# A change to a kernel

A Trainium2 kernel in raw Bass. Each change is traced through the code before it is run; then its result is given, and at the end why.

## The inputs

From the reference program:

~~~python
D_MODEL = 1024
BATCH = 1
SEQ = 1024
DEPTH = 2
DEC_BATCH = 8
DEC_SEQ = 8
PAST_LEN = 4096
PAGE_SIZE = 128
N_META = 16
W_A = D_MODEL // 4
W_B = D_MODEL // 4
W_C = D_MODEL // 2
D_MIX = W_A + W_B + W_C
H_A = 4
BW_A = W_A // H_A
CONV_W = 4
LRU_C = 8.0
HD_B = 64
H_B = W_B // HD_B
LORA_W = 32
LORA_A = 32
GN_EPS = 64e-5
H_C = 8
V_DIM = W_C // H_C
NOPE_DIM = 64
ROPE_DIM = 32
Q_RANK = D_MODEL // 4
KV_RANK = D_MODEL // 4
ROPE_THETA = 10000.0
Q_BLOCK = 128
ATTN_SCALE = (NOPE_DIM + ROPE_DIM) ** -0.5
DN_ALPHA = (2 * DEPTH) ** 0.25
DN_BETA = (8 * DEPTH) ** -0.25
_SEG = (W_A, W_A, W_B, W_B, Q_RANK, KV_RANK, ROPE_DIM, W_C)
D_IN = sum(_SEG)
SPLIT_IDX = tuple(int(i) for i in np.cumsum(_SEG)[:-1])
F32 = jnp.float32
NEG_INF = -1e30
kernel_name = 'hymba_rglru_rwkv7_mla_step'
~~~

The reference program's inputs, by name, type and shape:

~~~text
x_prompt: float32 [1, 1024, 1024]
x_sample: float32 [8, 8, 1024]
cache_ckv: float32 [2, 320, 128, 256]
cache_krope: float32 [2, 320, 128, 32]
state_conv: float32 [2, 8, 3, 256]
state_lru: float32 [2, 8, 256]
state_shift: float32 [2, 8, 256]
state_wkv: float32 [2, 8, 4, 64, 64]
page_table: int32 [8, 32]
meta_tokens: float32 [16, 1024]
w_in: float32 [2, 1024, 2080]
conv_w: float32 [2, 4, 256]
conv_b: float32 [2, 256]
lru_wr: float32 [2, 4, 64, 64]
lru_br: float32 [2, 256]
lru_wi: float32 [2, 4, 64, 64]
lru_bi: float32 [2, 256]
lru_lambda: float32 [2, 256]
rk_mix: float32 [2, 5, 256]
rk_wr: float32 [2, 256, 256]
rk_wk: float32 [2, 256, 256]
rk_wv: float32 [2, 256, 256]
rk_w0: float32 [2, 256]
rk_w1: float32 [2, 256, 32]
rk_w2: float32 [2, 32, 256]
rk_a0: float32 [2, 256]
rk_a1: float32 [2, 256, 32]
rk_a2: float32 [2, 32, 256]
rk_kk: float32 [2, 256]
rk_ka: float32 [2, 256]
rk_rk: float32 [2, 4, 64]
rk_gn_g: float32 [2, 256]
rk_gn_b: float32 [2, 256]
q_norm: float32 [2, 256]
kv_norm: float32 [2, 256]
w_uq: float32 [2, 256, 768]
w_uk: float32 [2, 256, 8, 64]
w_uv: float32 [2, 256, 8, 64]
w_out: float32 [2, 1024, 1024]
ln_g: float32 [2, 1024]
ln_b: float32 [2, 1024]
~~~

## The kernel

This version passes the check below. Parts that the changes do not touch are left out, as marked.

~~~python
from contextlib import ExitStack
import numpy as np
import concourse.bass as bass
from concourse import mybir
F32 = mybir.dt.float32
I32 = mybir.dt.int32
U32 = mybir.dt.uint32
ALU = mybir.AluOpType
ACT = mybir.ActivationFunctionType
AX = mybir.AxisListType.X
P = 128
DEPTH = 2
# ... lines 13 to 18 left out
T = TP + NS
# ... lines 20 to 22 left out
WA = 256
# ... lines 24 to 29 left out
R = 256
# ... lines 31 to 48 left out
for _n, _w in (("conv_w", 2 * CW), ("conv_b", 2), ("br", 2), ("bi", 2), ("lam", 2), ("mix", 10),
# ... lines 50 to 55 left out
C_ROPE = C_SQ
C_ROW = C_ROPE + T
C_NEW = C_ROW + RT
C_EPS = C_NEW + 2 * TS
# ... lines 60 to 62 left out
def constants():
# ... lines 64 to 87 left out
    c[:, C_ROW:C_ROW + RT] = held.reshape(RT, P).T
# ... lines 89 to 97 left out
def carve(work, *shapes):
    at, out = 0, []
    for shape in shapes:
        n = int(np.prod(shape))
# ... lines 102 to 115 left out
def at(work, start, *shape):
    return carve(work[:, start:start + int(np.prod(shape))], shape)[0]
# ... lines 118 to 128 left out
def decoder(nc, consts, xT, x_tok, w_z, lru_w, pf, prow, lnrow, sconv, slru, sshift,
# ... lines 130 to 132 left out
    with ctx:
# ... lines 134 to 153 left out
        m.psum = ctx.enter_context(nc.psum_tensor("psum", [P, 8, 512], F32))
        m.bank = [m.psum[:, i, :] for i in range(8)]
        m.const = sb("const_sb", [P, C_N])
# ... lines 157 to 176 left out
        with nc.Block() as block:
            @block.sync
            def _(sp):
# ... lines 180 to 184 left out
                sp.dma_start(m.const[:, :], m.consts).then_inc(m.s_const, 16)
# ... lines 186 to 197 left out
Z_JOBS = [("z", 0), ("z", 1), ("z", 2), ("z", 3), ("gate", 0), ("gate", 1), ("tanh", 0), ("exp", 0),
          ("z", 4), ("z", 5), ("norm", 0), ("z", 6), ("z", 7), ("norm", 1), ("root", 0)] + \
         [("z", i) for i in range(8, len(Z_TILES))]
AUX_AT = {("gate", 0): 0, ("gate", 1): 6, ("norm", 0): 12, ("norm", 1): 15}
def project_block(nc, m):
    sem, layer, const = m.sem, m.layer, m.const
# ... lines 204 to 226 left out
    xc, r_sb, i_sb, th, slru, lam, c8, hend, shift, shend = carve(
# ... lines 228 to 236 left out
    one = const[:, C_ONE * P:(C_ONE + 1) * P]
# ... lines 238 to 242 left out
    with nc.Block() as block:
        @block.sync
        def _(sp):
# ... lines 246 to 273 left out
            sp.dma_start(rw.rkw, m.rk_w[layer]).then_inc(m.s_ld, 16)
# ... lines 275 to 297 left out
        def _(pe):
# ... lines 299 to 304 left out
            for job, i in Z_JOBS:
# ... lines 306 to 325 left out
                if job == "gate":
# ... lines 327 to 333 left out
                if job == "norm":
# ... lines 335 to 343 left out
        def _(act):
# ... lines 345 to 347 left out
            nc.scalar.activation(lam[:, 1, :], lam[:, 0, :], ACT.Exp, scale=-1.0).then_inc(s_lam, 1)
            act.wait_ge(s_c8, 1)
            nc.scalar.activation(lam[:, 3, :], lam[:, 2, :], ACT.Ln).then_inc(s_lam, 1)
            for job, i in Z_JOBS:
                name = Z_TILES[i]
                if job == "z":
# ... lines 354 to 356 left out
                    for n in range(NG):
# ... lines 358 to 363 left out
                        elif name == "kr":
                            last = nc.scalar.copy(kr[64:P, span(n)], bank[n][64:P, 0:G])
                        elif name[:-1] in sq:
                            if name == "ckv1" and n == 0:
                                act.wait_ge(s_kr, 1)
                            nc.scalar.copy({"cq": cq, "ckv": ckv}[name[:-1]][:, b, span(n)], src)
                            last = nc.scalar.activation(sq[name[:-1]][:, b, span(n)], src, ACT.Square)
                        else:
                            to, off, smpl = (ua, CX, ua_s[b][:, :, CX:CX + TS]) if name[:2] == "ua" else \
                                            (ub, 1, ub_s[b][:, :, 0:TS])
                            last = nc.scalar.copy(to[:, b, off + n * G:off + n * G + w], src[:, 0:w])
                            if n == 2:
                                last = nc.scalar.copy(smpl, src[:, GP:G].rearrange("p (s t) -> p s t", s=NB))
                    last.then_inc(s_ze, 1)
                if job == "gate":
                    for n in range(6):
                        act.wait_ge(s_aux, AUX_AT[job, i] + n + 1)
                        nc.scalar.activation((r_sb, i_sb)[n // 3][:, i, span(n % 3)], aux[n % 2][:, 0:G],
                                             ACT.Sigmoid, bias=par(m, ("br", "bi")[n // 3], i)).then_inc(s_auxe, 1)
                if job == "tanh":
                    act.wait_ge(s_c8, 6)
                    act.wait_ge(s_auxe, 12)
                    for b in range(2):
                        nc.scalar.activation(th[:, b, :], r_sb[:, b, :], ACT.Tanh,
                                             scale=c8[:, 1, b:b + 1]).then_inc(s_tanh, 1)
                if job == "exp":
                    act.wait_ge(s_tanh, 2)
                    for b in range(2):
                        nc.scalar.activation(r_sb[:, b, :], r_sb[:, b, :], ACT.Exp,
                                             scale=c8[:, 0, b:b + 1]).then_inc(s_exp, 1)
# ... lines 394 to 397 left out
                if job == "norm":
                    for n in range(NG):
# ... lines 400 to 403 left out
                        nc.scalar.activation(root[:, k % 2, :], aux[(AUX_AT[job, i] + n) % 2][:, 0:G], ACT.Sqrt,
                                             scale=1.0 / R, bias=const[:, C_EPS:C_EPS + 1]).then_inc(s_auxe, 1)
        @block.vector
        def _(dve):
# ... lines 408 to 423 left out
            dve.wait_ge(s_c8, 3)
            nc.vector.tensor_tensor(lam[:, 7, :], lam[:, 5, :], lam[:, 6, :], ALU.add).then_inc(s_c8, 1)
            dve.wait_ge(s_c8, 4)
            nc.vector.tensor_scalar(c8[:, 0, :], lam[:, 7, :], -LRU_C, None, ALU.mult).then_inc(s_c8, 1)
            nc.vector.tensor_scalar(c8[:, 1, :], lam[:, 7, :], LRU_C, None, ALU.mult).then_inc(s_c8, 1)
            for b in range(2):
                dve.wait_ge(s_ze, b + 1)
                for tap in range(CW):
                    w = par(m, "conv_w", 2 * tap + b)
                    for out, src in ((xc[:, b, 0:TP], ua[:, b, tap:tap + TP]),
                                     (smp(xc[:, b, :]), ua_s[b][:, :, tap:tap + TS])):
                        if tap == 0:
                            ins = nc.vector.tensor_scalar(out, src, w, par(m, "conv_b", b), ALU.mult, ALU.add)
                        else:
                            ins = nc.vector.scalar_tensor_tensor(out, src, w, out, ALU.mult, ALU.add)
                    if tap < CW - 1:
                        link(ins)
                ins.then_inc(s_xc, 1)
            dve.wait_ge(s_ze, 3)
            if layer == 0:
                dve.wait_ge(m.s_const, 48)
                nc.vector.tensor_scalar(m.pages[:, :], m.pages_in[:, :], float(PAGE // KEYS),
                                        const[:, C_EPS + 2:C_EPS + 3], ALU.mult, ALU.add)
            link(nc.vector.tensor_tensor(kr[64:P, :], kr[64:P, :], const[64:P, C_ROPE:C_ROPE + T], ALU.mult))
            link(nc.vector.tensor_copy(mixed[64:96, 5, :], kr[96:P, :]))
            nc.vector.tensor_tensor(kr[64:96, :], kr[64:96, :], mixed[64:96, 5, :], ALU.add).then_inc(s_kr, 1)
            for b in range(2):
                dve.wait_ge(s_exp, b + 1)
                link(nc.vector.tensor_tensor(mixed[:, 6 + b, :], r_sb[:, b, :], r_sb[:, b, :], ALU.mult))
                nc.vector.scalar_tensor_tensor(th[:, b, :], mixed[:, 6 + b, :], 1.0, th[:, b, :], ALU.add,
                                               ALU.mult).then_inc(s_m2, 1)
                link(nc.vector.tensor_tensor(i_sb[:, b, :], i_sb[:, b, :], xc[:, b, :], ALU.mult))
            def normalise(i):
                x, gain = (ckv, "kvn") if i == 0 else (cq, "qn")
                for n in range(NG):
                    k = NG * i + n
                    dve.wait_ge(s_auxe, AUX_AT["norm", i] + n + 1)
                    link(nc.vector.reciprocal(root[:, k % 2, :], root[:, k % 2, :]))
                    for b in range(2):
                        last = nc.vector.scalar_tensor_tensor(x[:, b, span(n)], x[:, b, span(n)],
                                                              par(m, gain, b), root[:, k % 2, :], ALU.mult, ALU.mult)
                    last.then_inc(s_root, 1)
            normalise(0)
            normalise(1)
            for b in range(2):
                dve.wait_ge(s_mult, b + 1)
                a, bb = r_sb[:, b, :], i_sb[:, b, :]
                nc.vector.memset(th[:, b, 0:1], 1.0)
                link(nc.vector.memset(a[:, 0:1], 0.0))
                link(nc.vector.tensor_tensor(bb, bb, th[:, b, :], ALU.mult))
                first = smp(a)[:, :, 0:1]
                sl = slru[:, b, :].rearrange("p (s o) -> p s o", o=1)
                link(nc.vector.tensor_tensor(sl, sl, first, ALU.mult))
                nc.vector.tensor_tensor(smp(bb)[:, :, 0:1], smp(bb)[:, :, 0:1], sl, ALU.add)
                link(nc.vector.memset(first, 0.0))
                link(nc.vector.tensor_tensor_scan(xc[:, b, :], a, bb, 0.0, ALU.mult, ALU.add))
                nc.vector.tensor_copy(hend[:, b, 0:1], xc[:, b, TP - 1:TP])
                nc.vector.tensor_copy(hend[:, b, 1:1 + NB].rearrange("p (s o) -> p s o", o=1),
                                      smp(xc[:, b, :])[:, :, TS - 1:TS]).then_inc(s_h, 1)
            for b in range(2):
                dve.wait_ge(s_ze, Z_TILES.index("g0") + b + 1)
# ... lines 485 to 501 stand in the diff
def rwkv_weights(m):
    w = Memory()
    w.rkw, w.w1, w.w2 = carve(m.work[:, X_AT + DK * T:], (2, 3, WA), (2, 2 * LORA), (2, WA))
    w.prow, w.s_in = carve(m.work[:, W_AT[1] + 8 * Z_COLS - 8 * Z_AT[Z_LOADS[-2]]:W_AT[0]], (7, WA), (NB, 2, HD))
    return w
def rwkv_block(nc, m):
    sem, layer, const = m.sem, m.layer, m.const
    s_ld = m.s_ld
    m.s_wq, m.s_wk, m.s_wuv = sem("s_wq"), sem("s_wk"), sem("s_wuv")
    s_fold = sem("s_fold")
    s_gnt = sem("s_gnt")
    s_mix = sem("s_mix")
    s_lo1 = sem("s_lo1")
    s_lo1e = sem("s_lo1e")
    s_rkv = sem("s_rkv")
    s_rkve = sem("s_rkve")
    s_lo2 = sem("s_lo2")
    s_lo2e = sem("s_lo2e")
    s_sg = sem("s_sg")
    s_kk = sem("s_kk")
    s_cum = sem("s_cum")
    s_p = sem("s_p2")
    s_sq = sem("s_sq2")
    s_ss = sem("s_ss")
    s_rn = sem("s_rn")
    s_keys = sem("s_keys")
    s_hat = sem("s_hat")
    s_fl = sem("s_fl")
    s_fle = sem("s_fle")
    s_bon = sem("s_bon")
    s_bv = sem("s_bv")
    s_pe = {k: sem("s_pe_" + k) for k in SOLVE}
    s_x = sem("s_x")
    s_pow = {k: sem("s_pow_" + k) for k in ("n2", "n4", "n8")}
    s_turn = {k: sem("s_turn_" + k) for k in ("n2", "n4", "z3")}
    s_akv = sem("s_akv")
    s_z = sem("s_z2")
    s_mid = sem("s_mid")
    s_wu = sem("s_wu")
    s_wte = sem("s_wte")
    s_rd = sem("s_rd")
    s_u = sem("s_u")
    s_wr = sem("s_wr")
    s_state = sem("s_state")
    s_o2 = sem("s_o2")
    s_ob = sem("s_ob")
    s_var = sem("s_var2")
    s_gr = sem("s_gr")
    s_nb = sem("s_nb")
    s_xh = sem("s_xh")
    s_on = sem("s_on")
    s_of = sem("s_of")
    s_ofe = sem("s_ofe")
    s_dve = sem("s_dve2")
    s_sto = sem("s_sto2")
    rw = rwkv_weights(m)
    rkw, w1, w2, prow, s_in = rw.rkw, rw.w1, rw.w2, rw.prow, rw.s_in
    (wl, s_out, s_run, gnb, rest, du, xm, tw, r_sb, k_sb, v_sb, wa, sg, logd, dec, kk, sqj, ss,
     bbkm, rk, sc4, na, btkt, rt, bk, bv, pc, net, nd, z, n2, n2t, n4, n4t, n8, zt, mid, wu, wt, u, ob, stats,
     mv, nb, xh, on) = carve(
        m.work[:, 0:X_AT + DK * T], (2, 2, 2 * LORA), (1 + NB, 2, HD), (2, 2, HD),
        (2,), (10,), (2, P), (3, 2, P), (2, P), (WA,), (WA,), (3, WA), (2 * WA,), (WA,), (WA,), (4, WA), (WA,), (WA,),
        (2, H_B), (2, WA), (WA,), (H_B,), (2, 2, WA), (2, WA), (WA,), (3, 2, WA), (3, WA),
        (3, 2, P // CH), (H_B, CH), (H_B, CH), (5, H_B, CH), *([(H_B, CH)] * 7), (2, 2, 2 * P), (2, 2 * P),
        (2, P), (WA,), (H_B, 6), (H_B, 4), (H_B,), (WA,), (WA,))
    fm, X = carve(m.work[:, X_AT + DK * T + 2262:], (2, 2, 4 * P), (2, H_B, P))
    ident = const[:, 0:P]
    LOGD = 0.5 * float(np.exp(-0.5))
    C4 = P // CH
    def sqc(n):
        return const[:, n * P:(n + 1) * P]
    mask_x = sqc(C_MX)
    mask_e = const[:, C_ME * P:C_ME * P + CH]
    ident_c = const[:, C_ME * P + CH:C_ME * P + 2 * CH]
    def heads(x):
        return x.rearrange("p (h j) -> p h j", h=H_B)
    def per_head(x):
        return x.rearrange("p (h o) -> p h o", o=1).to_broadcast([P, H_B, HD])
    def flat(x):
        return x.rearrange("p a b -> p (a b)")
    def four(x):
        return x.rearrange("p (o n) -> p o n", o=1).to_broadcast([P, H_B, CH])
    def prm(n):
        return prow[:, n, :]
    def head(hf, p):
        return slice((2 * hf + p) * HD, (2 * hf + p + 1) * HD)
    def rows(c):
        return slice(CH * c, CH * (c + 1))
    NP_CH = -(-TP // CH)
    def chunk(t, c):
        return t * C4 + c if t < RT_P else NP_CH + (t - RT_P) * C4 + c
    def steps(t):
        if t >= RT_P:
            return [range(C4)]
        return [range(c, c + 1) for c in range(C4) if chunk(t, c) < NP_CH]
    def steps_to(t):
        return sum(len(steps(i)) for i in range(t))
    def state_in(q):
        return s_run[:, q % 2] if q < NP_CH else s_in[:, q - NP_CH]
    def state_out(q):
        return s_run[:, (q + 1) % 2] if q < NP_CH - 1 else s_out[:, q - NP_CH + 1]
    def run(stages):
        for stage, t, k in RWKV_ORDER:
            if stage in stages:
                stages[stage](t, k)
    N_LD = 16 * 6
    with nc.Block() as block:
        @block.sync
        def _(sp):
            pw = prompt_weights(m)
            for k in range(2):
                sp.dma_start(pw.wuq[:, k], m.wuq[layer, :, k].rearrange("p (h n) -> p h n", h=H_C)).then_inc(m.s_wq, 16)
            sp.dma_start(pw.wuk, m.wuk[layer]).then_inc(m.s_wk, 16)
            sp.dma_start(pw.wuv, m.wuv[layer]).then_inc(m.s_wuv, 16)
            sp.wait_ge(s_state, steps_to(RT) + 1)
            sp.dma_start(m.o_wkv[layer], s_out).then_inc(s_sto, 16)
            sp.wait_ge(s_sto, 16)
        @block.gpsimd
        def _(pool):
            half = const[:, C_EPS + 1:C_EPS + 2].to_broadcast([P, H_B])
            def keys_norm(t, _):
                pool.wait_ge(s_ss, t + 1)
                nc.gpsimd.tensor_tensor(ss[:, 1, :], ss[:, 0, :], half, ALU.pow).then_inc(s_rn, 1)
            def norm(t, _):
                pool.wait_ge(s_var, t + 1)
                nc.gpsimd.tensor_tensor(mv[:, :, 3], mv[:, :, 2], half, ALU.pow).then_inc(s_gr, 1)
            run({"keys_norm": keys_norm, "norm": norm})
        @block.tensor
        def _(pe):
            bank = m.bank
            def low(t, _):
                pe.wait_ge(s_fold, 1)
                if t >= 1:
                    pe.wait_ge(s_fle, 2 * t)
                for n in range(2):
                    for k in range(2):
                        last = nc.tensor.matmul(bank[7][0:2 * LORA, 0:P], wl[:, n, k, :],
# ... lines 639 to 652 stand in the diff
                for i in range(2):
                    last = nc.tensor.matmul(bank[7][:, i * WA:(i + 1) * WA], tw[0:LORA + 1, i, :], w2[0:LORA + 1, i, :],
                                            start=True, stop=True)
# ... lines 656 to 662 stand in the diff
                for k in range(2):
                    last = nc.tensor.matmul(bank[3][:, WA + 4 * k:WA + 4 * k + 4], logd[:, k * P:(k + 1) * P],
                                            sqc(C_B32)[:, 0:P:CH], start=True, stop=True)
                last.then_inc(s_cum, 1)
            def flip(t, _):
                pe.wait_ge(s_keys, t + 1)
                if t >= 3:
                    pe.wait_ge(s_ofe, t - 2)
                for hf in range(2):
                    for i, x in enumerate((na[:, t % 2, 0], rt, btkt[:, 0], btkt[:, 1])):
                        last = nc.tensor.transpose(bank[(7, 2)[hf]][:, i * P:(i + 1) * P], x[:, hf * P:(hf + 1) * P],
                                                   ident)
                    last.then_inc(s_fl, 1)
            def prod(t, _):
                pe.wait_ge(s_fle, 2 * t + 2)
                for hf in range(2):
                    for i in range(2):
                        for c in range(C4):
                            for p in range(2):
                                f = fm[64 * p:64 * p + 64, t % 2, hf]
                                at = hf * P + i * 2 * CH
                                last = nc.tensor.matmul(
                                    bank[2 + p][rows(c), at:at + 2 * CH],
                                    f[:, (2 + i) * P + CH * c:(2 + i) * P + CH * (c + 1)],
                                    f[:, 0:2 * P].rearrange("p (e n) -> p e n", e=2)[:, :, rows(c)],
                                    start=True, stop=True)
                last.then_inc(s_pe["prod"], 1)
            def small(t, bank_, lhs, rhs):
                for g in range(H_B):
                    for c in range(C4):
                        last = nc.tensor.matmul(bank_[rows(c), g * CH:(g + 1) * CH], lhs[rows(c), g, 0:CH],
                                                rhs[rows(c), g, 0:CH], start=True, stop=True)
                return last
            def squares(t, _):
                pe.wait_ge(s_x, 3 * t + 2)
                if t >= 1:
                    pe.wait_ge(s_wu, t)
                    pe.wait_ge(s_wte, t)
                small(t, bank[5], X[:, t % 2], nd).then_inc(s_pe["n2"], 1)
                for hf in range(2):
                    for p in range(2):
                        for c in range(C4):
                            last = nc.tensor.matmul(bank[6][rows(c), head(hf, p)],
                                                    X[rows(c), t % 2, 2 * p + hf, 2 * CH:3 * CH],
                                                    v_sb[rows(c), t % 3, head(hf, p)], start=True, stop=True)
                last.then_inc(s_pe["n2"], 1)
            def z1(t, _):
                pe.wait_ge(s_turn["n2"], t + 1)
                pe.wait_ge(s_pow["n2"], t + 1)
                small(t, bank[5], n2t, n2).then_inc(s_pe["z1"], 1)
                pe.wait_ge(s_x, 3 * t + 3)
                pe.wait_ge(s_akv, t + 1)
                small(t, bank[6], n2, z[:, 0]).then_inc(s_pe["z1"], 1)
            def z2(t, _):
                pe.wait_ge(s_turn["n4"], t + 1)
                pe.wait_ge(s_pow["n4"], t + 1)
                small(t, bank[5], n4t, n4).then_inc(s_pe["z2"], 1)
                pe.wait_ge(s_z, 4 * t + 1)
                small(t, bank[6], n4, z[:, 1]).then_inc(s_pe["z2"], 1)
            def z3(t, _):
                pe.wait_ge(s_pow["n8"], t + 1)
                pe.wait_ge(s_z, 4 * t + 2)
                small(t, bank[6], n8, z[:, 2]).then_inc(s_pe["z3"], 1)
            def middle(t, _):
                pe.wait_ge(s_turn["z3"], t + 1)
                pe.wait_ge(s_x, 3 * t + 1)
                small(t, bank[5], net, zt).then_inc(s_pe["mid"], 1)
            def zf(t, _):
                pe.wait_ge(s_mid, t + 1)
                pe.wait_ge(s_z, 4 * t + 3)
                small(t, bank[6], mid, z[:, 3]).then_inc(s_pe["zf"], 1)
# ... lines 734 to 747 left out
            def read(t, k):
# ... lines 749 to 757 left out
                    state = state_in(chunk(t, c))
                    for hf in range(2):
                        for p in range(2):
                            r = slice(64 * p, 64 * p + 64)
                            nc.tensor.matmul(bank[p][rows(c), hf * HD:(hf + 1) * HD], wt[r, t % 2, hf * P + CH * c:
                                                                                        hf * P + CH * (c + 1)],
                                             state[r, hf, :], start=hf == 0, stop=True, skip_group_check=True)
                            last = nc.tensor.matmul(bank[p][rows(c), P + hf * HD:P + (hf + 1) * HD],
                                                    fm[r, t % 2, hf, P + CH * c:P + CH * (c + 1)],
                                                    state[r, hf, :], start=False, stop=False,
                                                    skip_group_check=True)
                            if hf == 1 and c == steps(t)[k][-1]:
                                last.then_inc(s_rd, 1)
            def write(t, k):
                if k >= len(steps(t)):
                    return
                n = steps_to(t) + k
                pe.wait_ge(s_u, n + 1)
                pe.wait_ge(s_hat, t + 1)
                if n >= 1:
                    pe.wait_ge(s_state, n + 1)
                for i, c in enumerate(steps(t)[k]):
                    if i >= 1:
                        pe.wait_ge(s_wr, chunk(t, c))
                    for hf in range(2):
                        for p in range(2):
                            out = bank[4][64 * p:64 * p + 64, i * P + hf * HD:i * P + (hf + 1) * HD]
                            nc.tensor.matmul(out, bk[rows(c), t % 3, 0, head(hf, p)],
                                             u[rows(c), hf, p * HD:(p + 1) * HD], start=True, stop=False)
                            last = nc.tensor.matmul(out, bk[rows(c), t % 3, 1, head(hf, p)],
                                                    v_sb[rows(c), t % 3, head(hf, p)], start=False, stop=True)
                    last.then_inc(s_wr, 1)
            def out(t, _):
                pe.wait_ge(s_u, steps_to(t + 1))
                for hf in range(2):
                    for i in range(2):
                        for p in range(2):
                            for c in [c for g in steps(t) for c in g]:
                                x = u[rows(c), hf, p * HD:(p + 1) * HD] if i == 0 else \
                                    v_sb[rows(c), t % 3, head(hf, p)]
                                last = nc.tensor.matmul(bank[p][rows(c), P + hf * HD:P + (hf + 1) * HD],
                                                        X[rows(c), t % 2, 2 * p + hf, (2 * i + 1) * CH:(2 * i + 2) * CH],
                                                        x, start=False, stop=i == 1, skip_group_check=True)
                last.then_inc(s_o2, 1)
            def gate(t, _):
                pe.wait_ge(s_on, t + 1)
                pe.wait_ge(s_lo2e, min(t + 4, RT))
                for k in range(2):
                    last = nc.tensor.transpose(bank[7][:, k * P:(k + 1) * P], on[:, k * P:(k + 1) * P], ident)
                last.then_inc(s_of, 1)
            pe.wait_ge(s_ld, N_LD)
            for k in range(2):
                last = nc.tensor.transpose(bank[4][:, k * P:(k + 1) * P], prow[:, 6, k * P:(k + 1) * P], ident)
            last.then_inc(s_gnt, 1)
            run({"low": low, "proj": proj, "lora": lora, "sums": sums, "flip": flip, "prod": prod, "n2": squares,
                 "z1": z1, "z2": z2, "z3": z3, "mid": middle, "zf": zf, "wu": wus, "wt": wts, "read": read,
                 "write": write, "out": out, "gate": gate})
        @block.scalar
        def _(act):
            bank = m.bank
            def low(t, _):
# ... lines 819 to 833 stand in the diff
                    act.wait_ge(s_sg, t)
                nc.scalar.activation(wa, bank[7], ACT.Tanh, scale=0.5).then_inc(s_lo2e, 1)
            def sums(t, _):
                act.wait_ge(s_kk, t + 1)
                for h in range(H_B):
                    last = nc.scalar.activation(heads(sqj)[:, h], heads(kk)[:, h], ACT.Square,
                                                accum_out=ss[:, 0, h:h + 1])
                last.then_inc(s_sq, 1)
                act.wait_ge(s_cum, t + 1)
                if t >= 1:
                    act.wait_ge(s_hat, t)
                for i, (src, sign) in enumerate(((bank[2][:, 0:WA], -1.0), (bank[2][:, 0:WA], 1.0),
                                                 (bank[2][:, WA:2 * WA], -1.0), (bank[3][:, 0:WA], -1.0))):
                    nc.scalar.activation(dec[:, i, :], src, ACT.Exp, scale=sign * LOGD)
                nc.scalar.activation(pc[:, t % 3], bank[3][:, WA:WA + 8].rearrange("p (k c) -> p k c", k=2), ACT.Exp,
                                     scale=-LOGD).then_inc(s_p, 1)
            def flip(t, _):
                for hf in range(2):
                    act.wait_ge(s_fl, 2 * t + hf + 1)
                    if t >= 2 and hf == 0:
                        act.wait_ge(s_rd, 2 * steps_to(t - 1))
                    nc.scalar.copy(fm[:, t % 2, hf, :], bank[(7, 2)[hf]]).then_inc(s_fle, 1)
            def bonus_(t, _):
                act.wait_ge(s_bon, t + 1)
                if t >= 3:
                    act.wait_ge(s_on, t - 2)
                for h in range(H_B):
                    last = nc.scalar.activation(heads(bv[:, t % 3])[:, h], heads(v_sb[:, t % 3])[:, h], ACT.Copy,
                                                scale=sc4[:, h:h + 1])
                last.then_inc(s_bv, 1)
            def take(name, after, to, done):
                def stage(t, _):
                    act.wait_ge(s_pe[name], after(t))
                    nc.scalar.copy(flat(to), bank[5][:, 0:P]).then_inc(done, 1)
                return stage
            first_of_two = lambda t: 2 * t + 1
            def squares(t, _):
                act.wait_ge(s_pe["n2"], 2 * t + 1)
                nc.scalar.copy(flat(n2), bank[5][:, 0:P]).then_inc(s_pow["n2"], 1)
                act.wait_ge(s_pe["n2"], 2 * t + 2)
                nc.scalar.copy(na[:, t % 2, 1], bank[6][:, 0:WA]).then_inc(s_akv, 1)
            def wus(t, _):
                act.wait_ge(s_pe["wu"], t + 1)
                if t >= 2:
                    act.wait_ge(s_u, steps_to(t - 1))
                nc.scalar.copy(flat(wu[:, t % 2]), bank[5]).then_inc(s_wu, 1)
            def wts(t, _):
                act.wait_ge(s_pe["wt"], t + 1)
                if t >= 2:
                    act.wait_ge(s_rd, 2 * steps_to(t - 1))
                nc.scalar.copy(wt[:, t % 2], bank[6][:, 0:WA]).then_inc(s_wte, 1)
            def out(t, _):
                act.wait_ge(s_o2, t + 1)
                if t >= 1:
                    act.wait_ge(s_var, t)
                nc.scalar.copy(ob.rearrange("p (f b j) -> p b f j", f=2, b=2),
                               m.psum[:, 0:2, P:2 * P].rearrange("p b (f j) -> p b f j", f=2)).then_inc(s_ob, 1)
            def centre(t, _):
                act.wait_ge(s_nb, t + 1)
                if t >= 1:
                    act.wait_ge(s_on, t)
                for h in range(H_B):
                    last = nc.scalar.activation(heads(xh)[:, h], heads(ob)[:, h], ACT.Identity, scale=mv[:, h, 3:4],
                                                bias=nb[:, h:h + 1])
                last.then_inc(s_xh, 1)
            act.wait_ge(s_ld, N_LD)
            run({"low": low, "proj": proj, "lora": lora, "sums": sums, "flip": flip, "bonus": bonus_, "n2": squares,
                 "z1": take("z1", first_of_two, n4, s_pow["n4"]), "z2": take("z2", first_of_two, n8, s_pow["n8"]),
                 "mid": take("mid", lambda t: t + 1, mid, s_mid), "wu": wus, "wt": wts, "out": out, "centre": centre})
        @block.vector
        def _(dve):
            bank = m.bank
            chain, mark = [0], [0]
            def link(ins):
                chain[0] += 1
                ins.then_inc(s_dve, 1)
                dve.wait_ge(s_dve, chain[0])
            def note(ins):
                chain[0] += 1
                ins.then_inc(s_dve, 1)
                mark[0] = chain[0]
            def noted():
                dve.wait_ge(s_dve, mark[0])
            def gain(i, k):
                a = PF["mix"][0] + 2 * i + k
                return m.pfs[:, a:a + 1]
            def mix(t, _):
                c = t * P
# ... lines 922 to 928 stand in the diff
                                                              ALU.mult, ALU.add)
                last.then_inc(s_mix, 1)
            def decay(t, _):
                dve.wait_ge(s_lo2e, t + 1)
                if t >= 1:
# ... lines 934 to 940 stand in the diff
            def keys_norm(t, _):
                dve.wait_ge(s_sg, t + 1)
                note(nc.vector.scalar_tensor_tensor(bbkm[:, 1], sg, -1.0, prm(3), ALU.add, ALU.mult))
                dve.wait_ge(s_sq, t + 1)
                nc.vector.tensor_scalar(ss[:, 0, :], ss[:, 0, :], 1e-24, None, ALU.max).then_inc(s_ss, 1)
                noted()
                note(nc.vector.scalar_tensor_tensor(bbkm[:, 1], bbkm[:, 1], 1.0, k_sb, ALU.add, ALU.mult))
            def unit(t, _):
                dve.wait_ge(s_rn, t + 1)
                dve.wait_ge(s_kk, t + 1)
                link(nc.vector.tensor_tensor(heads(kk), heads(kk), per_head(ss[:, 1, :]), ALU.mult))
                note(nc.vector.tensor_tensor(bbkm[:, 0], kk, sg, ALU.mult))
            def twice(x):
                return x.rearrange("p (o n) -> p o n", o=1).to_broadcast([P, 2, WA])
            def keys_decay(t, _):
                dve.wait_ge(s_p, t + 1)
                if t >= 1:
                    dve.wait_ge(s_fl, 2 * t)
                if t >= 2:
                    dve.wait_ge(s_pe["wu"], t - 1)
                nc.vector.scalar_tensor_tensor(na[:, t % 2, 0], kk, -1.0, dec[:, 2], ALU.mult, ALU.mult)
                nc.vector.tensor_tensor(rt, r_sb, dec[:, 0], ALU.mult)
                noted()
                nc.vector.tensor_tensor(btkt, bbkm, twice(dec[:, 1]), ALU.mult).then_inc(s_keys, 1)
                if t >= 3:
                    dve.wait_ge(s_wr, chunk(t - 2, 0))
                nc.vector.tensor_tensor(bk[:, t % 3], bbkm, twice(dec[:, 3]), ALU.mult).then_inc(s_hat, 1)
            def bonus_(t, _):
                link(nc.vector.tensor_tensor(rk, r_sb, bbkm[:, 1], ALU.mult))
                link(nc.vector.tensor_tensor(rk, rk, prm(4), ALU.mult))
                if t >= 1:
                    dve.wait_ge(s_bv, t)
                nc.vector.tensor_reduce(sc4, heads(rk), AX, ALU.add).then_inc(s_bon, 1)
            def prod(t, _):
                dve.wait_ge(s_pe["prod"], t + 1)
                if t >= 2:
                    dve.wait_ge(s_o2, t - 1)
                both = m.psum[:, 2:4, 0:2 * P].rearrange("p b (f n) -> p b f n", f=2)
                note(nc.vector.tensor_tensor(X[:, t % 2].rearrange("p (b f) n -> p b f n", b=2), both,
                                             mask_x.rearrange("p (a o n) -> p a o n", a=1, o=1)
                                             .to_broadcast([P, 2, 2, P]), ALU.mult))
                if t >= 1:
                    dve.wait_ge(s_pe["mid"], t)
                nc.vector.tensor_tensor(net.rearrange("p (b f) n -> p b f n", b=2), both[:, :, :, 0:CH],
                                        mask_e.rearrange("p (a o n) -> p a o n", a=1, o=1)
                                        .to_broadcast([P, 2, 2, CH]), ALU.mult).then_inc(s_x, 1)
                noted()
                nc.vector.transpose(flat(nd), X[:, t % 2, :, 0:CH]).then_inc(s_x, 1)
                nc.vector.tensor_tensor(z[:, 0], X[:, t % 2, :, 0:CH], four(ident_c), ALU.add).then_inc(s_x, 1)
            def turned(to, src, done):
                nc.vector.transpose(flat(to), flat(src)).then_inc(done, 1)
            def add(zi, name, k):
                dve.wait_ge(s_pe[name], k)
                src = bank[6][:, 0:P].rearrange("p (g n) -> p g n", g=H_B)
                nc.vector.tensor_tensor(z[:, zi + 1], z[:, zi], src, ALU.add).then_inc(s_z, 1)
            def squares(t, _):
                dve.wait_ge(s_pow["n2"], t + 1)
                turned(n2t, n2, s_turn["n2"])
            def z1(t, _):
                dve.wait_ge(s_x, 3 * t + 3)
                dve.wait_ge(s_pow["n4"], t + 1)
                turned(n4t, n4, s_turn["n4"])
                add(0, "z1", 2 * t + 2)
# ... lines 1004 to 1006 left out
            def z3(t, _):
                dve.wait_ge(s_z, 4 * t + 2)
                add(2, "z3", t + 1)
                dve.wait_ge(s_z, 4 * t + 3)
                turned(zt, z[:, 3], s_turn["z3"])
            def zf(t, _):
                add(3, "zf", t + 1)
            def read(t, k):
# ... lines 1015 to 1022 left out
            def write(t, k):
# ... lines 1024 to 1042 left out
            def norm(t, _):
# ... lines 1044 to 1051 left out
            def centre(t, _):
# ... lines 1053 to 1062 left out
            def gate(t, _):
# ... lines 1064 to 1078 left out
            a = PF["mix"][0]
# ... lines 1080 to 1089 left out
            run({"mix": mix, "decay": decay, "keys_norm": keys_norm, "unit": unit, "keys_decay": keys_decay,
                 "bonus": bonus_, "prod": prod, "n2": squares, "z1": z1, "z2": z2, "z3": z3, "zf": zf, "read": read,
                 "write": write, "norm": norm, "centre": centre, "finish": finish, "gate": gate})
# ... lines 1093 to 1109 left out
for _p in range(PAIRS):
# ... lines 1111 to 1116 left out
    if _p >= 1:
        PIECES += [(_s + 2, 0, "rt", _p - 1, 0), (_s + 2, 1, "norm", _p - 1, 0), (_s + 3, 0, "norm", _p - 1, 1)]
PIECES += [(FIRST[PAIRS - 1] + 3, 1, "turn8", 0, 0), (N_STEP, 1, "rt", PAIRS - 1, 0),
           (N_STEP + 1, 0, "norm", PAIRS - 1, 1), (N_STEP + 1, 1, "norm", PAIRS - 1, 0)]
# ... lines 1121 to 1124 left out
ON_DVE = [sum(1 for x in JOBS[:j] if x[0] in ("q", "norm", "turn8")) for j in range(len(JOBS) + 1)]
# ... lines 1126 to 1129 left out
def prompt_block(nc, m):
    sem, layer, const = m.sem, m.layer, m.const
# ... lines 1132 to 1160 left out
    ident = const[:, 0:P]
    mask8 = const[:, C_M8:C_M8 + LAST]
# ... lines 1163 to 1179 left out
    with nc.Block() as block:
# ... lines 1181 to 1198 left out
        def _(pe):
# ... lines 1200 to 1233 left out
            def norm(j, p, half):
# ... lines 1235 to 1245 left out
            KINDS = {"q": q_part, "k": k_part, "lat": lat, "rt": sums_turned, "norm": norm, "turn8": turn8}
# ... lines 1247 to 1342 left out
        def _(act):
            def q_part(j, h, g):
                nc.scalar.copy(qt[0:NOPE, h // 2 % 2, h % 2, span(g)], bank_of(j)[0:NOPE, 0:G]).then_inc(s_ja, 1)
            def k_part(j, p, g):
                for u in range(2):
                    last = nc.scalar.copy(kt[0:NOPE, p % 2, u, span(g)], bank_of(j)[u * NOPE:(u + 1) * NOPE, 0:G])
                last.then_inc(s_ja, 1)
            def lat(j, h, _):
                both = bank_of(j)[:, 0:2 * (NS + LAST)].rearrange("p (k n) -> p k n", k=2)
                nc.scalar.copy(q8[:, :, h * LAST:(h + 1) * LAST], both[:, :, 0:LAST])
                for k in range(2):
                    last = nc.scalar.copy(m.qlat[:, k, :, h * TS:(h + 1) * TS],
                                          both[:, k, LAST:LAST + NS].rearrange("p (b t) -> p b t", b=NB))
                last.then_inc(s_ja, 1)
            def sums_turned(j, p, _):
                nc.scalar.copy(rT, bank_of(j)[0:2 * N_FULL, 0:P]).then_inc(s_ja, 1)
# ... lines 1359 to 1363 left out
            def soften(i, u):
# ... lines 1365 to 1367 left out
                nc.scalar.activation(pr[:, i % 2, u * N_FULL * P:u * N_FULL * P + keys(i)], scores_of(i, u), ACT.Exp,
                                     bias=mx[:, 2 * (i % 2) + u:2 * (i % 2) + u + 1], scale=SCALE,
                                     accum_out=total).then_inc(s_p, 1)
            def take(i, g):
# ... lines 1372 to 1375 left out
                nc.scalar.copy(pT[0:w, i % 2, 4 * g * P:(4 * g + len(c)) * P],
                               m.bank[4 + at % 2][0:w, 0:len(c) * P]).then_inc(s_pte, 1)
            def value(t):
                n = Q_TILES[t][1]
                act.wait_ge(s_v, t + 1)
                nc.scalar.copy(val[0:n, t, :], m.bank[6 + t % 2][0:n, :]).then_inc(s_ve, 1)
# ... lines 1382 to 1405 left out
        def _(dve):
# ... lines 1407 to 1411 left out
            def q_part(j, h, g):
                n = slice(C_ROPE + g * G, C_ROPE + (g + 1) * G)
                to = qt[64:96, h // 2 % 2, h % 2, span(g)]
                nc.vector.tensor_tensor(to, bank_of(j)[64:96, 0:G], const[64:96, n], ALU.mult)
                if ON_DVE[j]:
                    dve.wait_ge(s_jd, ON_DVE[j])
                link(nc.vector.tensor_tensor(rope_t[64:96], bank_of(j)[96:P, 0:G], const[96:P, n], ALU.mult))
# ... lines 1419 to 1425 left out
            def norm(j, p, half):
# ... lines 1427 to 1438 left out
            KINDS = {"q": q_part, "norm": norm, "turn8": turn8}
# ... lines 1440 to 1447 left out
            def maxima(i, u):
# ... lines 1449 to 1452 left out
                else:
                    diag = m.bank[2 * u + t // 4][:, t % 4 * P:(t % 4 + 1) * P]
                    mask = const[:, C_CAUS * P:(C_CAUS + 1) * P]
# ... lines 1456 to 1514 left out
def sample_block(nc, m):
    sem, layer, const = m.sem, m.layer, m.const
# ... lines 1517 to 1554 left out
    ident = const[:, 0:P]
# ... lines 1556 to 1562 left out
    with nc.Block() as block:
# ... lines 1564 to 1675 left out
        def _(act):
            act.wait_ge(s_ownk, 1)
            for i in range(2):
                nc.scalar.copy(newk[0:2 * TS, 2 * i:2 * i + 2, :].rearrange("p u r -> p (u r)"),
                               m.bank[4 + i][0:2 * TS, :]).then_inc(s_ownk, 1)
            act.wait_ge(s_ownm, 2)
            for u in range(NU):
                nc.scalar.activation(pown[:, u, :], pown[:, u, :], ACT.Exp, bias=negm[:, u:u + 1], scale=SCALE,
                                     accum_out=lrun[:, u:u + 1]).then_inc(s_owne, 1)
            act.wait_ge(s_ownp, 1)
            nc.scalar.copy(powT[0:2 * TS, :, :].rearrange("p u n -> p (u n)"), m.bank[2][0:2 * TS, :]).then_inc(s_ownk, 1)
            act.wait_ge(s_owno, 1)
            for i in range(2):
                nc.scalar.copy(O[:, 2 * i:2 * i + 2, :].rearrange("p u r -> p (u r)"), m.bank[6 + i]).then_inc(s_o0, 1)
            def exps(n):
# ... lines 1691 to 1694 left out
                nc.scalar.activation(pr.rearrange("p (j a n) -> p a j n", j=KEYS, a=SW),
                                     m.psum[:, 0:SW, 0:KEYS * CH].rearrange("p a (j n) -> p a j n", j=KEYS), ACT.Exp,
                                     bias=neg, scale=SCALE, accum_out=lsum[:, n:n + 1]).then_inc(s_e, 1)
                nc.scalar.activation(alpha[:, n:n + 1], before(n), ACT.Exp, bias=neg, scale=-1.0).then_inc(s_al, 1)
            def turned(n):
                for h in range(2):
# ... lines 1701 to 1703 left out
                    nc.scalar.copy(pT[:, n % 2, 4 * h:4 * h + 4, :].rearrange("p j n -> p (j n)"),
                                   m.bank[4 + h]).then_inc(s_tne, 1)
            def final(u):
                for k in range(2):
                    act.wait_ge(s_tn, TURN_AT["final", u, k] + 1)
                    for s in range(2):
                        last = nc.scalar.copy(olat[:, k, :, (2 * u + s) * TS:(2 * u + s + 1) * TS],
# ... lines 1711 to 1721 left out
        def _(dve):
# ... lines 1723 to 1761 left out
            link(nc.vector.tensor_tensor(pown, m.bank[0][:, 0:NS].rearrange("p (u n) -> p u n", u=NU),
                                         const[:, C_NEW:C_NEW + 2 * TS].rearrange("p (o n) -> p o n", o=1)
# ... lines 1764 to 1786 left out
def output_block(nc, m):
    sem, layer, const = m.sem, m.layer, m.const
# ... lines 1789 to 1809 left out
    ident = const[:, 0:P]
# ... lines 1811 to 1815 left out
    with nc.Block() as block:
# ... lines 1817 to 1860 left out
        def _(act):
            for t, (lo, n) in enumerate(TOK_TILES if more else []):
                for half in range(2):
                    act.wait_ge(s_tr, 2 * t + half + 1)
                    nc.scalar.copy(xT[:, 4 * half:4 * half + 4, lo:lo + n],
# ... lines 1866 to 1868 left out
        def _(pool):
            for t, (lo, n) in enumerate(TOK_TILES):
                pool.wait_ge(s_var, t + 1)
                nc.gpsimd.tensor_tensor(mv[0:n, t % 2, 3:4], mv[0:n, t % 2, 2:3],
                                        const[0:n, C_EPS + 1:C_EPS + 2], ALU.pow).then_inc(s_rstd, 1)
# ... lines 1874 to 1908 left out
def kernel(**inputs):
# ... lines 1910 to 1985 left out
    conv = r["o_conv"].transpose(0, 3, 4, 2, 1).reshape(L, 1 + NB, CW - 1, WA)
    lru_h = r["o_lru"].transpose(0, 3, 2, 1).reshape(L, 1 + NB, WA)
    shift = r["o_shift"].transpose(0, 3, 2, 1).reshape(L, 1 + NB, WA)
# ... lines 1989 to 1995 left out
~~~

## The check

Each version is built for the chip and then run in the instruction-level simulator with its race detector on. The run must end, and the outputs must be finite and agree with the reference within bounds. A version can fail by a data race, a semaphore race, a deadlock, NaN or inf, wrong values, a read of memory that it has not written, or a refusal by the build. The simulator fills memory that was never written with NaN and refuses most reads of bytes that still belong to an earlier tile.

## Change 1, to the kernel above

~~~diff
--- before.py
+++ after.py
@@ -485,17 +485,18 @@
                 nc.vector.tensor_tensor(mixed[:, b, :], mixed[:, b, :], xc[:, b, :], ALU.mult)
 SOLVE = ["prod", "n2", "z1", "z2", "z3", "mid", "zf", "wu", "wt"]
 BESIDE = {
-    "prod": [("low", 1, 0), ("read", -1, 0), ("norm", -2, 0)],
-    "n2": [("proj", 1, 0), ("lora", 1, 0), ("write", -1, 0)],
-    "z1": [("read", -1, 1), ("decay", 1, 0), ("centre", -2, 0)],
+    "prod": [("low", 1, 0), ("read", -1, 0), ("proj", 1, 0), ("norm", -2, 0)],
+    "n2": [("proj", 1, 1), ("lora", 1, 0), ("write", -1, 0)],
+    "z1": [("read", -1, 1), ("proj", 1, 2), ("decay", 1, 0), ("centre", -2, 0)],
     "z2": [("write", -1, 1), ("sums", 1, 0), ("finish", -2, 0)],
-    "z3": [("read", -1, 2), ("keys_norm", 1, 0), ("gate", -2, 0)],
-    "mid": [("write", -1, 2), ("unit", 1, 0)],
+    "z3": [("read", -1, 2), ("keys_norm", 1, 0)],
+    "mid": [("write", -1, 2), ("gate", -2, 0), ("unit", 1, 0)],
     "zf": [("read", -1, 3), ("keys_decay", 1, 0)],
     "wu": [("write", -1, 3), ("flip", 1, 0), ("out", -1, 0)],
     "wt": [("bonus", 1, 0), ("mix", 2, 0)]}
-FRONT = ["mix", "low", "proj", "lora", "decay", "sums", "keys_norm", "unit", "keys_decay", "flip", "bonus"]
-RWKV_ORDER = [(f, 0, 0) for f in FRONT] + [("mix", 1, 0)]
+FRONT = [("mix", 0), ("low", 0), ("proj", 0), ("proj", 1), ("proj", 2), ("lora", 0), ("decay", 0), ("sums", 0),
+         ("keys_norm", 0), ("unit", 0), ("keys_decay", 0), ("flip", 0), ("bonus", 0)]
+RWKV_ORDER = [(f, 0, k) for f, k in FRONT] + [("mix", 1, 0)]
 for _t in range(RT + 2):
     for _s in SOLVE:
         RWKV_ORDER += [(_n, _t + _d, _k) for _n, _d, _k in [(_s, 0, 0)] + BESIDE[_s] if 0 <= _t + _d < RT]
@@ -639,14 +640,14 @@
                                                 m.ub[:, k, 1 - n + t * P:1 - n + (t + 1) * P],
                                                 start=n == 0 and k == 0, stop=n == 1 and k == 1)
                 last.then_inc(s_lo1, 1)
-            def proj(t, _):
+            def proj(t, n):
                 pe.wait_ge(s_mix, t + 1)
                 if t >= 1:
                     pe.wait_ge(s_x, 3 * t - 2)
-                for i in range(3):
-                    for k in range(2):
-                        last = nc.tensor.matmul(bank[2 + i // 2][:, (i % 2) * WA:(i % 2 + 1) * WA], xm[:, i, k, :],
-                                                rkw[:, k, i, :], start=k == 0, stop=k == 1)
+                i = (1, 0, 2)[n]
+                for k in range(2):
+                    last = nc.tensor.matmul(bank[2 + i // 2][:, (i % 2) * WA:(i % 2 + 1) * WA], xm[:, i, k, :],
+                                            rkw[:, k, i, :], start=k == 0, stop=k == 1)
                 last.then_inc(s_rkv, 1)
             def lora(t, _):
                 pe.wait_ge(s_lo1e, t + 1)
@@ -656,7 +657,7 @@
                 last.then_inc(s_lo2, 1)
             def sums(t, _):
                 pe.wait_ge(s_sg, t + 1)
-                pe.wait_ge(s_rkve, t + 1)
+                pe.wait_ge(s_rkve, 3 * t + 3)
                 for i, c in enumerate((C_MI, C_MS, C_GT)):
                     nc.tensor.matmul(bank[2 + i // 2][:, (i % 2) * WA:(i % 2 + 1) * WA], sqc(c), logd,
                                      start=True, stop=True)
@@ -819,15 +820,19 @@
                 act.wait_ge(s_lo1, t + 1)
                 nc.scalar.activation(tw[0:LORA, 0, :], bank[7][0:LORA, 0:P], ACT.Tanh)
                 nc.scalar.copy(tw[0:LORA, 1, :], bank[7][LORA:2 * LORA, 0:P]).then_inc(s_lo1e, 1)
-            def proj(t, _):
-                act.wait_ge(s_rkv, t + 1)
-                if t >= 1:
+            def proj(t, n):
+                act.wait_ge(s_rkv, 3 * t + n + 1)
+                if t >= 1 and n < 2:
                     act.wait_ge(s_bon, t)
-                if t >= 3:
-                    act.wait_ge(s_o2, t - 2)
-                nc.scalar.activation(k_sb, bank[2][:, WA:2 * WA], ACT.Copy, scale=const[:, C_ROW + t:C_ROW + t + 1])
-                nc.scalar.copy(r_sb, bank[2][:, 0:WA])
-                nc.scalar.copy(v_sb[:, t % 3], bank[3][:, 0:WA]).then_inc(s_rkve, 1)
+                if n == 0:
+                    nc.scalar.activation(k_sb, bank[2][:, WA:2 * WA], ACT.Copy,
+                                         scale=const[:, C_ROW + t:C_ROW + t + 1]).then_inc(s_rkve, 1)
+                if n == 1:
+                    nc.scalar.copy(r_sb, bank[2][:, 0:WA]).then_inc(s_rkve, 1)
+                if n == 2:
+                    if t >= 3:
+                        act.wait_ge(s_o2, t - 2)
+                    nc.scalar.copy(v_sb[:, t % 3], bank[3][:, 0:WA]).then_inc(s_rkve, 1)
             def lora(t, _):
                 act.wait_ge(s_lo2, t + 1)
                 if t >= 1:
@@ -922,7 +927,7 @@
                 now, prev = m.ub[:, :, 1 + c:1 + c + P], m.ub[:, :, c:c + P]
                 link(nc.vector.tensor_tensor(du, prev, now, ALU.subtract))
                 if t >= 1:
-                    dve.wait_ge(s_rkv, t)
+                    dve.wait_ge(s_rkv, 3 * t)
                 for j, i in enumerate((0, 2, 3)):
                     for k in range(2):
                         last = nc.vector.scalar_tensor_tensor(xm[:, j, k, :], du[:, k, :], gain(i, k), now[:, k, :],
@@ -934,7 +939,7 @@
                     dve.wait_ge(s_cum, t)
                 nc.vector.tensor_scalar(logd, wa[:, 0:WA], 1.0, const[:, C_ROW + t:C_ROW + t + 1], ALU.add, ALU.mult)
                 nc.vector.tensor_scalar(sg, wa[:, WA:2 * WA], 1.0, 0.5, ALU.add, ALU.mult).then_inc(s_sg, 1)
-                dve.wait_ge(s_rkve, t + 1)
+                dve.wait_ge(s_rkve, 3 * t + 1)
                 if t >= 1:
                     dve.wait_ge(s_sq, t)
                 nc.vector.tensor_tensor(kk, k_sb, prm(2), ALU.mult).then_inc(s_kk, 1)
~~~

### Trace

1. The hunks, in the diff's order.
 - `BESIDE`: `proj` becomes three jobs, `("proj", 1, 0)` at prod, `("proj", 1, 1)` at n2 and `("proj", 1, 2)` at z1. `gate` moves from z3 to mid.
 - `FRONT` / `RWKV_ORDER`: entries become (stage, k); proj 0, 1 and 2 stand in a row for t = 0.
 - PE `proj(t, n)`: one operand per call, `i = (1, 0, 2)[n]`; banks 2 and 3, `xm`, `rkw`; `s_rkv` rises three times per t.
 - PE `sums`: waits `s_rkve` at 3t+3.
 - ACT `proj(t, n)`: copies k, r, v separately from banks 2, 2, 3; `s_rkve` rises three times per t.
 - DVE `mix`: waits `s_rkv` at 3t.
 - DVE `decay`: waits `s_rkve` at 3t+1.

2. Semaphore counts. Each PE call ends with one `last.then_inc(s_rkv, 1)`, and calls come in order n = 0, 1, 2. For t = 0 the values are 1, 2, 3; for t = 4 they are 13, 14, 15. ACT waits `3 * t + n + 1`: 1, 2, 3 and 13, 14, 15, which match. `mix(1)` waits 3, meaning all of t = 0 has read `xm`. `mix(t)` waits 3t, meaning proj(t-1, 2) is done. On ACT each n increments `s_rkve` once, so `sums` at 3t+3 means all three copies and `decay` at 3t+1 means the k copy. The counts close.

3. Could the split deadlock? Take iteration t, with t' = t+1. The PE queue has prod(t), low(t'), read(t-1,0), proj(t',0), n2(t), proj(t',1). proj(t',0) waits `s_mix` t'+1, from `mix` at wt of iteration t-1, and `s_x` at 3t'-2 = 3t+1, the first increment of DVE prod(t). DVE prod(t) waits on `s_pe["prod"]`, on an older `s_o2` and on an older `mid`, all earlier in the PE queue. `mix(t')` itself waits `s_rkv` 3t', completed by proj(t,2) at z1 of iteration t-1, which stands before wt. ACT proj(t',0) waits `s_bon` t', reached by bonus(t) at wt of iteration t-1. ACT proj(t',2) waits `s_o2` t'-2 = t-1, from out(t-2) at wu of iteration t-1. No cycle is visible.

4. Does any reader lose its data? `k_sb` is read in `decay` (after 3t+1) and in `keys_norm`, later on DVE. `r_sb` is read in `keys_decay`, after `s_p`; ACT produces that after `s_cum`, and PE `sums` waited 3t+3 first. `v_sb` is covered by that same chain before n2 reads it.
 For overwriting, k and r keep `s_bon`. v drops it, but ACT has already passed it in n = 0. v also keeps `s_o2` t-2, so out(t-3) is done; the writes of t-3 precede that out in the PE queue. This closes.

5. `gate` moved to mid. At iteration t it is gate(t-2), with bank 7 written under `s_on` t-1 (finish(t-2) at z2) and `s_lo2e` min(t+2, RT), meaning lora(t+1) has been read. The next bank 7 writer is flip(t+1) at wu, which waits `s_ofe` t-1. PE mid and write(t-1,2) precede it on the queue, and DVE meets gate after write(t-1,2) too. The DVE body of `gate` is left out; the visible waits give no cycle and no new overlap.

6. proj(t',0) against the DVE read of prod. DVE reads `m.psum[:, 2:4, 0:2 * P]` twice, for X and for net, and the net instruction carries the increment to 3t+1. PE waits for that value, and VectorE takes its instructions in strict FIFO, so both reads are over. The wait that closes it is `pe.wait_ge(s_x, 3 * t - 2)`.

7. Do the pieces of proj meet each other in PSUM? n = 0 has i = 1: `bank[2 + i // 2]` is bank 2, columns 256:512. n = 1 has i = 0: bank 2, columns 0:256. n = 2 has i = 2: bank 3, columns 0:256.
 ACT on `s_rkv` 3t+1 runs `nc.scalar.activation(k_sb, bank[2][:, WA:2 * WA], ...)`, reading bank 2 on all 128 partitions. Which wait holds the PE's n = 1 matmuls until that read ends? Its waits are `s_mix` t+1 and, for t >= 1, `s_x` 3t-2. Neither comes from ACT, and `s_rkve` is absent from PE `proj`.

8. First trip, t = 0. FRONT puts ("proj", 0), ("proj", 1) and ("proj", 2) next to each other, and DVE and GpSimd have no part in them. PE finishes the two matmuls of i = 1, raises `s_rkv` to 1, and goes straight into the two matmuls of i = 0 in bank 2: `s_mix` >= 1 is already met and the `s_x` wait is skipped. ACT starts reading bank 2, columns 256:512, on the same event. The PE write and the ACT read therefore overlap in one bank on all four quadrants. The columns are disjoint, so no byte is shared.
 The Trainium skill's PSUM page states that TensorE writes and ScalarE reads on one bank and quadrant collide even at disjoint columns, and that hardware raises `PSUM_COLLISION` instead of arbitrating.

9. Before the change, was this pair ordered? The old PE body wrote i = 0, 1, 2 and only then raised `s_rkv`, so all bank 2 writes ended before the ACT copies. The next bank 2 writer, `sums`, waited `s_rkve`. The pair is new with the split.
 Bank 3 for n = 2 against the r copy in bank 2 is a different bank and closes. Accumulation bits are also fine: i = 1 is complete before i = 0's `start` clears the bank's bits.

10. A middle trip, t' = 4 (iteration 3). proj(4,0) is followed on PE by n2(3), then proj(4,1). n2(3) waits `s_x` 3·3+2 = 11 and `s_wu`, `s_wte` at 3, from wu(2) and wt(2), which ACT ran before its k copy of t' = 4. None of these follows that copy. The spacing may hide the overlap in time, but nothing orders it. On the last trip, t' = RT-1, the same holds.

11. Weighing. Counts, queue order, buffer reuse and the moved gate close on printed lines. One fault stands: PE proj(t, 1) writes bank 2 while ACT proj(t, 0) reads bank 2, first met at t = 0, where the overlap follows directly from the adjacent calls. Values would stay right where only bytes are compared, so the remaining doubt is whether the detector works by bank or by byte. A bank conflict counts as a data race, so the forecast is a data race reported on bank 2 between the matmul for r and the ACT copy of k.

Verdict before the run: it fails with a data race (chance of passing: 22 in 100).

### Result

The version failed with a data race.

~~~text
PsumBankConflict: PSUM bank conflict (core 0): Activation READ(psum) and the earlier PE WRITE(psum) both use PSUM bank 2, partitions 0-31, and nothing orders them: the earlier instruction is PE instruction #442 and engine Activation is only synchronized with PE instructions through #440.
Prior Instruction I-968 :  PE Matmult out=[dt.float32@psum_set+1024:[[4096, 128], [1, 256]]] in=[dt.float32@work_set+18816:[[31800, 128], [1, 256]], dt.float32@work_set+2060:[[31800, 128], [1, 128]]] start_tensor_calc=False stop_tensor_calc=True tile_size=(128, 128) tile_position=(0, 0)  update:S[s_rkv]++1
Current Instruction I-4920 : ACT Activation wait:S[s_rkv]>=1 out=[dt.float32@work_set+3212:[[31800, 128], [1, 256]]] in=[dt.float32@psum_set+1280:[[4096, 128], [1, 256]], 0, dt.float32@const_sb_set+2256:[[2303, 128], [1, 1]], 0] func=ActivationFunctionType.Copy  update:S[s_rkve]++1
~~~

## Trying a fix

Steps 7 and 8 found this fault. The message's PE Matmult on `psum_set+1024` is the r product, `proj(0, 1)`; its ACT read at `psum_set+1280`, after `s_rkv`>=1, is the k copy. PE `proj` must wait for that copy's `s_rkve` increment before n = 1.

~~~diff
--- before.py
+++ after.py
@@ -645,4 +645,6 @@
                 if t >= 1:
                     pe.wait_ge(s_x, 3 * t - 2)
+                if n == 1:
+                    pe.wait_ge(s_rkve, 3 * t + 1)
                 i = (1, 0, 2)[n]
                 for k in range(2):
~~~

The value 3t+1 of `s_rkve` is raised by the k copy itself, so the bank 2 read ends before the r product starts. The v product uses bank 3, and `sums` still waits 3t+3. The new wait could only deadlock through ACT, but that copy needs `s_rkv` at 3t+1 and `s_bon` at t, both supplied earlier in order. What remains is a second fault in left-out lines, likely only around the moved `gate`. Chance of passing: 88 in 100.

The patched version passed the check.

The pass confirms that the new wait orders the pair in the simulator and brings no deadlock; the patched version was not run on a chip. It cures the fault, since the k copy itself raises the awaited count. It gives up the overlap of the r product with the k copy. Issuing the bank 3 product second, with ACT reordered to match, could keep an overlap there. The forecast's word on `gate` guessed at left-out lines.

## Why change 1 failed

Two engines may not use one PSUM bank and quadrant at the same time, so a write there must be ordered against the other engine's read, whatever the columns. The Trainium skill's PSUM page measures TensorE write against ScalarE read colliding even at disjoint columns, with error 1004 and mostly wrong reads, so a chip is exposed whenever the two overlap in time. Before the change, one `s_rkv` increment followed all six matmuls.

The trace in hindsight. Steps 7 and 8 decided it. The semaphore counts 1, 2, 3 and 13, 14, 15 recount correctly, as does 3·3+2 = 11 in step 10. The doubt in step 11, whether the detector works by bank or by byte, is settled: it reports the bank and partitions 0-31. Step 5 rested partly on the left-out DVE body of `gate`, and said so; the passing run of the patched version, which keeps the moved gate, raised no fault there in the simulator.

To carry over. When one stage's matmuls are split so that each piece signals on its own, check every PSUM bank and 32-partition quadrant the pieces share: a later piece's write there must be ordered against the other engine's access to the earlier piece, even at disjoint columns.
